# A change to a kernel

A Trainium2 kernel in Tile. Each change is traced through the code before it is run; then its result is given, and at the end why.

## The inputs

From the reference program:

~~~python
D_MODEL = 1024
BATCH = 1
SEQ = 512
DEPTH = 2
N_MIXERS = 3
ROPE_THETA = 500000.0
NORM_EPS = 1e-6
BLOCK = 128
NEG_INF = -1e30
SWA_HEADS = 16
SWA_KV_HEADS = 4
SWA_HEAD_DIM = D_MODEL // SWA_HEADS
SWA_GROUP = SWA_HEADS // SWA_KV_HEADS
SWA_WINDOW = 128
SWA_ROT = SWA_HEAD_DIM // 4
RWKV_HEAD_DIM = 64
RWKV_HEADS = D_MODEL // RWKV_HEAD_DIM
RWKV_DECAY_LORA = 64
RWKV_A_LORA = 64
RWKV_GATE_LORA = 160
RWKV_GN_EPS = 64e-5
MLA_HEADS = 16
MLA_NOPE = 64
MLA_ROPE = 32
MLA_V = 64
MLA_Q_LORA = 384
MLA_KV_LORA = 256
FFN_DIM = 2816
CONV_WIDTH = 3
F32 = jnp.float32
DEPTH_2 = 1
N_MEM = 256
A_HEADS = 4
A_HEAD_DIM = 64
A_V_DIM = 2 * A_HEAD_DIM
B_GROUPS = ((128, 1), (512, 4), (2048, 16))
B_HEADS_PER_GROUP = 4
B_HEAD_DIM = 128
C_HEADS = 4
C_HEAD_DIM = 128
N_BRANCHES = 3
BRANCH_WIDTH = 512
D_FF = -(-8 * D_MODEL // (3 * 256)) * 256
Q_BLOCK = 128
EPS = 1e-6
ALIBI_MAX_BIAS = 8.0
A_QK_COLS = A_HEADS * 2 * A_HEAD_DIM
A_V_COLS = A_HEADS * A_V_DIM
D_IN = sum(IN_SIZES)
def setup_inputs(seed=0):
    out = dict(first_inputs(seed))
    for name, value in second_inputs(seed + 1).items():
        if name != "x":
            out[name + "_2"] = value
    return out
def setup_inputs(seed=0):
    import zlib
    import numpy as np
    out = dict(_drawn_inputs(seed))
    spreads = {}
    factors = {'swa_q_gain': 6.419,
     'swa_k_gain': 5.587,
     'swa_sinks': 8.0,
     'rwkv_w1': 4.434,
     'rwkv_w2': 4.402,
     'rwkv_lnx_b': 7.229,
     'norm_mix_2': 4.928,
     'b_gate_2': 8.0,
     'a_q_norm_2': 8.0,
     'a_k_norm_2': 8.0,
     'a_lambda_q2_2': 44.368,
     'a_lambda_k2_2': 200.0,
     'a_subln_2': 29.43,
     'b_q_norm_2': 8.0,
     'b_k_norm_2': 8.0,
     'mem_norm_2': 8.0,
     'c_q_norm_2': 8.0,
     'c_k_norm_2': 8.0,
     'norm_ffn_2': 5.373}
    for name, (base, spread) in spreads.items():
        noise = np.random.default_rng([zlib.crc32(name.encode()), seed]).standard_normal(out[name].shape)
        drawn = base * np.exp(spread * noise) if base else spread * noise
        out[name] = __import__('jax').numpy.asarray(drawn.astype(out[name].dtype))
    for name, factor in factors.items():
        out[name] = (out[name] * factor).astype(out[name].dtype)
    return out
~~~

## The kernel

This version passes the check below. Parts that the changes do not touch are left out, as marked.

~~~python
from contextlib import ExitStack, contextmanager
import concourse.bass as bass
import concourse.tile as tile
import numpy as np
from concourse import mybir
F32 = mybir.dt.float32
F32R = mybir.dt.float32r
AF = mybir.ActivationFunctionType
ALU = mybir.AluOpType
AX = mybir.AxisListType
PSUM = bass.MemoryType.PSUM
P = 128
T = 512
D = 1024
KB = D // P
NT = T // P
FF = 2816
FB = FF // P
EPS = 1e-6
class Builder:
    def __init__(self, tc, ctx, ap, blocks=33):
        self.tc, self.nc, self.ap = tc, tc.nc, ap
        self.dp = ctx.enter_context(tc.tile_pool(name="drm", bufs=1, space=bass.MemoryType.DRAM))
        self.bp = ctx.enter_context(tc.tile_pool(name="blk", bufs=blocks))
        self.cp = ctx.enter_context(tc.tile_pool(name="cst", bufs=1))
        self.flip, self.dram, self.mem = 0, {}, None
    def blk(self, dt=F32, shape=None):
        return self.bp.tile(shape or [P, T], dt, name="b", tag="b")
    @contextmanager
    def phase(self, name, blocks, weights=True, **banks):
        self.nph = blocks
        with ExitStack() as st:
            def pool(tag, **kw):
                return st.enter_context(self.tc.tile_pool(name=name + tag, bufs=1, reuse_waits="tile", **kw))
            if weights:
                self.wp = pool("w")
            self.ph = pool("")
            if banks:
                st.enter_context(self.psum(name, **banks))
            yield
    @contextmanager
    def psum(self, name, **banks):
        self.banks = banks
        with self.tc.tile_pool(name=name + "p", bufs=1, reuse_waits="tile", space=PSUM) as self.pp:
            yield
    def pb(self, dt=F32):
        return self.ph.tile([P, T], dt, name="pb", tag="pb", bufs=self.nph)
    def lin(self):
        return self.bank("lin")
    def bank(self, tag):
        return self.pp.tile([P, T], F32, name=tag, tag=tag, bufs=self.banks[tag])
    def acc(self):
        return self.bank("acc")
    def att(self):
        return self.bank("att")
    def po(self):
        return self.bank("po")
    def sml(self, n, tag="s", bufs=None, dt=F32):
        return self.ph.tile([P, n], dt, name=tag, tag=f"{tag}{n}", bufs=bufs or 4)
    def const(self, name, dt=F32, pool=None):
        shape = list(self.ap[name].shape)
        t = (pool or self.cp).tile(shape, dt, name=name, tag=name)
        self.nc.sync.dma_start(out=t, in_=self.ap[name])
        return t
    def weights(self, src):
        nc = self.nc
        n = src.shape[-1]
        raw = self.wp.tile([P, 1024], F32, name="raw", tag="raw", bufs=4)
        nc.sync.dma_start(out=raw[:, :n], in_=src)
        wh = self.wp.tile([P, 1024], F32R, name="wh", tag="wh", bufs=2)
        wl = self.wp.tile([P, 1024], F32R, name="wl", tag="wl", bufs=2)
        nc.scalar.activation(wh[:, :n], raw[:, :n], AF.Copy)
        nc.vector.tensor_tensor(out=wl[:, :n], in0=raw[:, :n], in1=wh[:, :n].bitcast(F32), op=ALU.subtract)
        return wh, wl
    def split(self, src, h=None, l=None):
        nc = self.nc
        if h is None:
            h, l = self.blk(F32R), self.blk(F32R)
        nc.scalar.activation(h, src, AF.Copy)
        nc.vector.tensor_tensor(out=l, in0=src, in1=h.bitcast(F32), op=ALU.subtract)
        return h, l
    def mm3(self, ps, wh, wl, xh, xl, start, stop, shared=False):
        mm = self.nc.tensor.matmul
        mm(ps, lhsT=wh, rhs=xh, start=start, stop=False, skip_group_check=shared)
        mm(ps, lhsT=wh, rhs=xl, start=False, stop=False, skip_group_check=shared)
        mm(ps, lhsT=wl, rhs=xh, start=False, stop=stop, skip_group_check=shared)
    def lin_block(self, src, hs, nt=T):
        kb = len(hs)
        ps = self.lin()
        for k0 in range(0, kb, 8):
            k1 = min(kb, k0 + 8)
            wh, wl = self.weights(src[:, k0 * P:k1 * P])
            for k in range(k0, k1):
                c = slice((k - k0) * P, (k - k0 + 1) * P)
                self.mm3(ps[:, :nt], wh[:, c], wl[:, c], hs[k][0], hs[k][1], k == 0, k == kb - 1)
        return ps
    def lin_tok(self, src, hs, cols, nt=NT, t0=0):
        steps = self.tok_steps(src, hs, cols, nt, t0)
        while True:
            try:
                next(steps)
            except StopIteration as end:
                return end.value
    def tok_steps(self, src, hs, cols, nt=NT, t0=0):
        kb = len(hs)
        step = 1024 // cols
        per = T // cols
# ... lines 108 to 121 left out
    class Norm:
        def __init__(self, b, gain, parts=True):
            self.b, self.gain, self.hs, self.sum, self.parts = b, gain, [], None, parts
        def feed(self, x):
# ... lines 126 to 138 left out
            else:
                s = b.blk()
                nc.vector.tensor_tensor(out=s, in0=self.sum, in1=sq, op=ALU.add)
                self.sum = s
        def rows(self):
            b, nc = self.b, self.b.nc
            ps = b.acc()
            nc.tensor.matmul(ps, lhsT=b.ones, rhs=self.sum, start=True, stop=True)
            return b.rsqrt(ps, 1.0 / D, b.eps, b.blk())
        def cols(self):
            b, nc = self.b, self.b.nc
            ps = b.acc()
            for t in range(NT):
                nc.tensor.matmul(ps[:, t:t + 1], lhsT=self.sum[:, t * P:(t + 1) * P], rhs=b.ones[:, 0:1],
                                 start=True, stop=True)
            return b.rsqrt(ps[:, :NT], 1.0 / D, b.eps, b.sml(NT, "rc", 2))
    def rsqrt(self, src, scale, bias, out):
        self.nc.scalar.activation(out, src, AF.Ln, scale=scale, bias=bias)
        self.nc.scalar.activation(out, out, AF.Exp, scale=-0.5)
        return out
    def log_exp(self):
        self.tc.keep_in_program_order(self.nc.scalar.preload_act_table_set("natural_log_exp_and_others"))
    def evac(self, out, in_):
        self.flip ^= 1
        if self.flip:
            self.nc.scalar.activation(out, in_, AF.Copy)
        else:
            self.nc.vector.tensor_copy(out, in_)
    def setup(self):
        nc = self.nc
        self.ident = self.const("c_ident")
        self.ones = self.cp.tile([P, P], F32, name="ones", tag="ones")
        nc.vector.memset(self.ones, 1.0)
        self.epst = self.cp.tile([P, 1], F32, name="epst", tag="epst")
# ... lines 173 to 180 left out
    def v(self, name):
        o, n = VEC[name]
        return self.vec[:, o:o + n]
    def swa(self, norm):
# ... lines 185 to 189 left out
        gq = self.ph.tile([P, 64], F32, name="gq", tag="gq")
# ... lines 191 to 193 left out
        nsink = self.ph.tile([P, 16], F32, name="nsink", tag="nsink")
        nc.vector.tensor_scalar(nsink, sinks, -1.0, None, op0=ALU.mult)
        kT = [self.ph.tile([P, 4, T], F32R, name=f"swa_k{i}", tag=f"swa_k{i}") for i in range(2)]
        vt = [self.ph.tile([P, 256], F32, name="v", tag="v", bufs=4) for _ in range(NT)]
        def begin(ps, t):
            raw = self.pb()
            nc.scalar.activation(raw[:, :256], ps, AF.Copy, scale=rc[:, t:t + 1])
            sq = self.pb()
            nc.scalar.activation(sq[:, :256], raw[:, :256], AF.Square)
            ss = self.sml(4, "ss", 6)
            nc.vector.tensor_reduce(ss, sq[:, :256].rearrange("p (h d) -> p h d", d=64), axis=AX.X, op=ALU.add)
            self.rsqrt(ss, 1.0 / 64, self.eps, ss)
            return raw, ss
        def heads(raw, ss, t, g):
# ... lines 208 to 214 left out
            t4 = self.sml(128, "rt", 4).rearrange("p (f h d) -> p f h d", f=4, d=8)
            for f, (u, w) in enumerate(((a, cs), (bb, sn), (bb, cs), (a, sn))):
                nc.vector.tensor_tensor(out=t4[:, f], in0=u, in1=w, op=ALU.mult)
            nc.vector.tensor_tensor(out=a, in0=t4[:, 0], in1=t4[:, 1], op=ALU.subtract)
            nc.vector.tensor_tensor(out=bb, in0=t4[:, 2], in1=t4[:, 3], op=ALU.add)
            return n3
        def keys(t, raw, ss):
            kn = heads(raw, ss, t, gk)[:, :, None, :].to_broadcast([P, 4, 2, 64])
            kd = [self.pb(F32R).rearrange("p (h two d) -> p h two d", two=2, d=64) for _ in range(2)]
            nc.scalar.activation(kd[0], kn, AF.Copy)
            nc.vector.tensor_tensor(out=kd[1], in0=kn, in1=kd[0].bitcast(F32), op=ALU.subtract)
            for i in range(2):
                ps = self.acc()
                for j in range(4):
                    nc.tensor.transpose(ps[:, j * P:(j + 1) * P], kd[i][:, j].rearrange("p two d -> p (two d)").bitcast(F32),
                                        self.ident)
                self.evac(kT[i][:, :, t * P:(t + 1) * P], ps.rearrange("p (h t) -> p h t", t=P))
        qT = {}
        def queries(g, t, raw, ss):
            qn = heads(raw, ss, t, gq)
            q = self.pb(F32R)
            q4 = q.rearrange("p (h two d) -> p h two d", two=2, d=64)
            nc.scalar.activation(q4[:, :, 0], qn, AF.Copy)
            nc.vector.tensor_tensor(out=q4[:, :, 1], in0=qn, in1=q4[:, :, 0].bitcast(F32), op=ALU.subtract)
            return g, t, q
        def stack(g, t, q):
            ps = self.acc()
            for j in range(4):
                nc.tensor.transpose(ps[:, j * P:(j + 1) * P], q[:, j * P:(j + 1) * P].bitcast(F32), self.ident)
            qT[g, t] = self.blk(F32R)
            self.evac(qT[g, t], ps)
        groups = [(i, kvh) for kvh in range(4) for i in range(NT)]
        def window(i):
            lo, hi = max(0, i - 1), min(NT, i + 2)
            return lo, hi - lo
        def scores(i, kvh):
            lo, nb = window(i)
            res = []
            for j in range(4):
                ps = self.att()
                for m in range(2):
                    nc.tensor.matmul(ps[:, :nb * P], lhsT=qT[kvh, i][:, j * P:(j + 1) * P],
                                     rhs=kT[m][:, kvh, lo * P:(lo + nb) * P], start=m == 0, stop=m == 1)
                res.append(ps)
            return res
        def softmax(i, kvh, ps):
# ... lines 261 to 265 left out
            for j in range(4):
                s = self.pb() if kvh < 2 else self.blk()
                nc.vector.tensor_tensor_reduce(out=s[:, :w], in0=ps[j][:, :w], in1=mk, scale=1.0, scalar=-3e38,
                                               op0=ALU.add, op1=ALU.max, accum_out=mx[:, j:j + 1])
                sc.append(s)
# ... lines 271 to 283 left out
        def turn(i, kvh, sc, den):
            lo, nb = window(i)
            pts = []
            for kb in range(nb):
                ps = self.acc()
                for j in range(4):
                    nc.tensor.transpose(ps[:, j * P:(j + 1) * P], sc[j][:, kb * P:(kb + 1) * P], self.ident)
                pt = self.pb()
                self.evac(pt, ps)
                pts.append(pt)
            return pts, den
        def values(i, kvh, pts, den):
            lo, nb = window(i)
            po = self.acc()
            for j in range(4):
                for kb in range(nb):
                    nc.tensor.matmul(po[:, j * 64:(j + 1) * 64], lhsT=pts[kb][:, j * P:(j + 1) * P],
                                     rhs=vt[lo + kb][:, kvh * 64:(kvh + 1) * 64], start=kb == 0, stop=kb == nb - 1)
            ot = self.pb()
            nc.vector.tensor_tensor(
                out=ot[:, :256].rearrange("p (h d) -> p h d", d=64),
                in0=po[:, :256].rearrange("p (h d) -> p h d", d=64),
                in1=den[:, :, None].to_broadcast([P, 4, 64]), op=ALU.mult)
            return (ot,)
        def finish(i, kvh, ot):
            if i == 0:
                oT.extend((self.pb(F32R), self.pb(F32R)) for _ in range(2))
            ps = self.acc()
            for j in range(2):
                nc.tensor.transpose(ps[:, j * P:(j + 1) * P], ot[:, j * P:(j + 1) * P], self.ident)
            for j in range(2):
                h, l = oT[2 * kvh + j]
                c = slice(i * P, (i + 1) * P)
                nc.scalar.activation(h[:, c], ps[:, j * P:(j + 1) * P], AF.Copy)
                nc.vector.tensor_tensor(out=l[:, c], in0=ps[:, j * P:(j + 1) * P], in1=h[:, c].bitcast(F32),
                                        op=ALU.subtract)
        oT = []
        def project(part):
            nonlocal rc
            ps = yield from self.tok_steps(ap["swa_w"][part], norm.hs, 256)
            if part == 4:
                rc = norm.cols()
            if part == 5:
                for t in range(NT):
                    nc.scalar.activation(vt[t], ps[t], AF.Copy, scale=rc[:, t:t + 1])
            else:
                todo[part] = [(t, *begin(ps[t], t)) for t in range(NT)]
        def run(steps):
            for _ in steps:
                pass
        todo, rc = {}, None
        with self.psum("swa1", lin=2, att=3, acc=3):
# ... lines 336 to 347 left out
            stages = ((2, turn), (3, values), (4, finish))
            got, last = {}, None
            for n in range(len(groups) + stages[-1][0]):
                g, i = divmod(n, NT)
                if i == 0:
                    steps = project(g + 2) if g < 2 else iter(())
                    if last:
                        stack(*last)
                    last = None
                if n < len(groups):
                    got[n] = softmax(*groups[n], scores(*groups[n]))
                if last:
                    stack(*last)
                last = queries(g + 1, *todo[g + 1][i]) if g < 3 else None
                for back, stage in stages:
                    m = n - back
# ... lines 364 to 369 left out
    def project(self, src, hs, norm, perm=False):
        def order(t):
            return t.rearrange("p (i r) -> p r i", r=4) if perm else t
        for n in range(KB):
            ps = self.lin_block(src[n], hs)
            x = self.blk()
            self.nc.vector.tensor_tensor(out=x.rearrange("p (r i) -> p r i", r=4) if perm else x, in0=order(self.x[n]),
                                         in1=order(ps), op=ALU.add)
            self.x[n] = x
            if norm is not None:
                norm.feed(x)
    def rwkv_front(self, norm):
        nc, ap = self.nc, self.ap
        C = 64
        NC = T // C
        self.log_exp()
        rb = norm.rows()
        bones = self.const("c_rw_bones", pool=self.ph)
        rst = self.const("c_rw_rst", pool=self.ph)
        oka = self.ph.tile([P, KB], F32, name="oka", tag="oka")
# ... lines 390 to 394 left out
        def mix(i, get=self.pb):
            hs = []
            for n in range(KB):
                if len(hp) == n:
                    h = self.ph.tile([P, T + 2], F32, name="h", tag="h", bufs=KB)
                    nc.gpsimd.memset(h[:, 0:1], 0.0)
                    nc.gpsimd.memset(h[:, T + 1:T + 2], 0.0)
                    nc.vector.scalar_tensor_tensor(out=h[:, 1:T + 1], in0=self.x[n], scalar=g[:, n:n + 1], in1=rb,
                                                   op0=ALU.mult, op1=ALU.mult)
                    s = self.ph.tile([P, T], F32, name="xx", tag="xx", bufs=KB)
                    nc.vector.tensor_tensor(out=s, in0=h[:, 0:T], in1=h[:, 2:T + 2], op=ALU.add)
                    nc.vector.scalar_tensor_tensor(out=s, in0=s, scalar=0.5, in1=h[:, 1:T + 1], op0=ALU.mult,
                                                   op1=ALU.subtract)
                    self.spill("x", n, self.x[n])
                    hp.append(h)
                    xx.append(s)
                m = self.blk()
                nc.vector.scalar_tensor_tensor(out=m, in0=xx[n], scalar=mu[:, i * KB + n:i * KB + n + 1],
                                               in1=hp[n][:, 1:T + 1], op0=ALU.mult, op1=ALU.add)
                hs.append(self.split(m, get(F32R), get(F32R)))
            return hs
        def block(name, p, hs, keep=True):
            t = self.blk()
            self.evac(t, self.lin_block(ap[f"rw_{name}"][p], hs))
            if keep:
                self.spill(name, p, t)
            return t
        def padded():
            return self.ph.tile([P, NC, C + 1], F32, name="cp", tag="cp", bufs=3)
        for _ in self.mem or self.memory():
            pass
        hs = mix(0)
        self.x = [None] * KB
        def first(i, name, j, func):
            ps = self.lin_block(ap[f"rw_{name}1"][j], low[i])
            if func is not None:
                t = self.blk()
                nc.scalar.activation(t, ps, func)
                ps = t
            return self.split(ps)
        low = {1: mix(1), 4: mix(4, self.blk)}
        for p in (0, 1, 2):
            block("r", p, hs)
        zw = first(1, "w", 0, AF.Tanh)
        low[5] = mix(5)
        for p in (3, 4):
            block("r", p, hs)
        za = first(4, "a", 0, None)
        for p in (5, 6, 7):
            block("r", p, hs)
        sg = [first(5, "g", j, AF.Sigmoid) for j in range(2)]
        hk = mix(2)
        hv = None
        def low_rank(p):
            col = slice(p, p + 1)
            a = []
            for d in range(2):
                wh, wl = self.weights(ap["rw_l2"][d][p])
                for i, (n, z) in enumerate((("w", zw), ("a", za))):
                    ps = self.lin()
                    self.mm3(ps, wh[:, i * P:(i + 1) * P], wl[:, i * P:(i + 1) * P], z[0], z[1], True, True)
                    bias = self.v(n + "0")[:, d * KB + p:d * KB + p + 1]
                    if i:
                        a.append(self.blk())
                        nc.scalar.activation(a[d], ps, AF.Sigmoid, bias=bias)
                    else:
                        t, cp = padded(), padded()
                        nc.vector.memset(t[:, :, 0:1], 0.0)
                        nc.scalar.activation(t[:, :, 1:], ps.rearrange("p (c t) -> p c t", t=C), AF.Sigmoid, bias=bias)
                        nc.vector.tensor_tensor_scan(out=cp.rearrange("p c t -> p (c t)"), data0=rst,
                                                     data1=t.rearrange("p c t -> p (c t)"), initial=0.0,
                                                     op0=ALU.mult, op1=ALU.add)
                        if d:
                            nc.vector.tensor_tensor(out=t, in0=cp[:, :, C:].to_broadcast([P, NC, C + 1]), in1=cp,
                                                    op=ALU.subtract)
                            cp = t
                        self.spill(f"c{d}", p, cp.rearrange("p c t -> p (c t)"))
            t = self.blk()
            self.evac(t, self.lin_block(ap["rw_g2"][p], sg))
            self.spill("g", p, t)
            k = block("k", p, hk, False)
            sq = self.blk()
            nc.scalar.activation(sq, k, AF.Square, scale=self.v("k_k")[:, col])
            ps = self.acc()
            nc.tensor.matmul(ps, lhsT=bones, rhs=sq, start=True, stop=True)
            nc.vector.tensor_scalar(sq, ps, 1e-24, None, op0=ALU.max)
            return k, sq, a
        def keys(p, k, sq, a):
            col = slice(p, p + 1)
            self.rsqrt(sq, 1.0, 0.0, sq)
            kk = self.blk()
            nc.vector.scalar_tensor_tensor(out=kk, in0=k, scalar=self.v("k_k")[:, col], in1=sq, op0=ALU.mult,
                                           op1=ALU.mult)
            self.spill("kk", p, kk)
            for d in range(2):
                b = self.blk()
                nc.vector.tensor_tensor(out=b, in0=kk, in1=a[d], op=ALU.mult)
                self.spill(f"b{d}", p, b)
                nc.scalar.activation(a[d], a[d], AF.Identity, scale=ka[:, col], bias=oka[:, col])
                nc.vector.tensor_tensor(out=a[d], in0=a[d], in1=k, op=ALU.mult)
                self.spill(f"k{d}", p, a[d])
            r = self.fetch("r", p)
            nc.vector.tensor_tensor(out=sq, in0=a[0], in1=a[1], op=ALU.add)
            nc.vector.scalar_tensor_tensor(out=r, in0=r, scalar=self.v("r_k")[:, col], in1=sq, op0=ALU.mult,
                                           op1=ALU.mult)
            ps = self.acc()
            nc.tensor.matmul(ps, lhsT=bones, rhs=r, start=True, stop=True)
            t = block("v", p, hv)
            nc.vector.tensor_tensor(out=r, in0=t, in1=ps, op=ALU.mult)
            self.spill("bonus", p, r)
        todo = []
        for p in range(0, KB, 2):
            done, todo = todo, [(n, *low_rank(n)) for n in (p, p + 1)]
            hv = hv or mix(3)
            self.log_exp()
            for t in done:
                keys(*t)
        for t in todo:
            keys(*t)
    def spill(self, name, p, t):
        if name not in self.dram:
            self.dram[name] = self.dp.tile([KB, P, t.shape[-1]], F32, name=f"{name}d")
        self.nc.sync.dma_start(out=self.dram[name][p], in_=t)
    def fetch(self, name, p, t=None):
        t = self.blk() if t is None else t
        self.nc.sync.dma_start(out=t, in_=self.dram[name][p])
        return t
    def rwkv_scan(self):
        nc, ap = self.nc, self.ap
        C = 64
        NC = T // C
        CD = float(np.exp(-0.5))
        masks = self.const("c_rw_mask", pool=self.ph)
        bones = self.const("c_rw_bones", pool=self.ph)
        cent = self.const("c_rw_cent", pool=self.ph)
        gne = self.ph.tile([P, 1], F32, name="gne", tag="gne")
        nc.vector.memset(gne, 64e-5)
        self.log_exp()
        def c3(t):
            return t.rearrange("p (c t) -> p c t", t=C)
        def lane():
            return self.ph.tile([P, 32, 32], F32, name="lane", tag="lane", bufs=3)
        def prepare(p, q, at):
            kk, r = self.fetch("kk", p), self.fetch("r", p)
            res = []
            for d in range(2):
                e = self.ph.tile([P, NC, C + 1], F32, name="cp", tag="cp", bufs=3)
                self.fetch(f"c{d}", p, e.rearrange("p c t -> p (c t)"))
                b, k = (self.fetch(f"{n}{d}", p) for n in "bk")
                ei, ee = (e[:, :, 1:], e[:, :, :C]) if d == 0 else (e[:, :, :C], e[:, :, 1:])
                iv = self.pb()
                nc.scalar.activation(c3(iv), ei, AF.Exp, scale=CD)
                nc.scalar.activation(e, e, AF.Exp, scale=-CD)
                dc = self.ph.tile([P, NC], F32, name="dc", tag="dc", bufs=8)
                nc.vector.tensor_copy(dc, e[:, :, C if d == 0 else 0])
                ar = [self.pb(), self.pb()]
                bk = [self.pb(), self.pb()]
                ro, ao = (0, C) if d == 0 else (C, 0)
                def put(tiles, off, i0, i1, scalar=None):
                    for h in range(2):
                        o = tiles[h].rearrange("p (c x) -> p c x", x=2 * C)[:, :, off:off + C]
                        s = slice(h * 4, h * 4 + 4)
                        if scalar is None:
                            nc.vector.tensor_tensor(out=o, in0=i0[:, s], in1=i1[:, s], op=ALU.mult)
                        else:
                            nc.vector.scalar_tensor_tensor(out=o, in0=i0[:, s], scalar=scalar, in1=i1[:, s],
                                                           op0=ALU.mult, op1=ALU.mult)
                put(ar, ro, c3(r), ei)
                put(ar, ao, c3(kk), ee, -1.0)
                put(bk, ao, c3(b), c3(iv))
                put(bk, ro, c3(k), c3(iv))
                for h in range(2):
                    ps = [self.acc() for j in range(2)]
                    for c in range(4):
                        s = slice(c * P, (c + 1) * P)
                        for j in range(2):
                            nc.tensor.matmul(ps[j][:, s], lhsT=bk[h][64 * j:64 * j + 64, s],
                                             rhs=ar[h][64 * j:64 * j + 64, s], start=True, stop=True)
                    for j in range(2):
                        nc.vector.tensor_tensor(
                            out=at[d][h][:, (q * 2 + j) * 4:(q * 2 + j) * 4 + 4, :],
                            in0=ps[j].rearrange("p (c x) -> p c x", x=P),
                            in1=masks[:, d, None, :].to_broadcast([P, 4, P]), op=ALU.mult)
                bt = []
                for h in range(2):
                    ps = self.acc()
                    for c in range(4):
                        s = slice(c * P, (c + 1) * P)
                        nc.tensor.transpose(ps[:, s], bk[h][:, s], self.ident)
                    t = self.blk()
                    nc.scalar.activation(t, ps, AF.Copy)
                    bt.append(t)
                res.append([ar, bt, None, dc])
            return res
        def values(res, v):
            uvs = [[], []]
            for h in range(2):
                ps = self.acc()
                vv = self.blk()
                nc.scalar.activation(vv.rearrange("p (c a t) -> p c a t", a=2, t=C),
                                     c3(v)[:, h * 4:h * 4 + 4, None, :].to_broadcast([P, 4, 2, C]), AF.Copy)
                for c in range(4):
                    s = slice(c * P, (c + 1) * P)
                    nc.tensor.transpose(ps[:, s], vv[:, s], self.ident)
                for d in range(2):
                    t = self.blk()
                    vo, uo = (0, C) if d == 0 else (C, 0)
                    nc.gpsimd.memset(t[uo:uo + C, :], 0.0)
                    nc.scalar.activation(t[vo:vo + C, :], ps[vo:vo + C, :], AF.Copy)
                    uvs[d].append(t)
            for d in range(2):
                res[d][2] = uvs[d]
        def invert(at):
            quads = [(1, 0), (1, 32), (0, 64), (0, 96)]
            lo, hi = slice(0, 64), slice(64, 128)
            X = lane()
            for d, o in quads:
                for h in range(2):
                    nc.scalar.activation(X[o:o + 32, h * 16:h * 16 + 16, :], at[d][h][o:o + 32, :, o:o + 32], AF.Copy)
            L = lane()
            nc.vector.transpose(out=L[hi], in_=X[hi].rearrange("p m t -> p t m"))
            nc.vector.transpose(out=L[lo].rearrange("p i j -> p j i"), in_=X[lo].rearrange("p m t -> p t m"))
            X = lane()
            nc.vector.tensor_copy(X, L)
            nc.vector.memset(X.rearrange("p i j -> p (i j)")[:, 0:1024:33], 1.0)
            for j in range(1, 31):
                n = 31 - j
                tmp = self.ph.tile([P, 256], F32, name="tmp", tag="tmp", bufs=2)[:, :n * j].rearrange("p (n j) -> p n j", j=j)
# ... lines 623 to 626 left out
            for d, o in ((0, 64), (1, 32)):
                x = X[o:o + 32]
                nc.vector.transpose(out=et[o:o + 32].rearrange("p m s -> p s m"),
                                    in_=x.rearrange("p i j -> p j i") if d == 0 else x)
            E = lane()
            nc.vector.transpose(out=E[hi].rearrange("p m t -> p t m"), in_=X[hi])
# ... lines 633 to 635 left out
            for h in range(2):
# ... lines 637 to 641 left out
                                         rhs=et[a:a + 32, h * 16 + m, :], start=True, stop=True)
                for d in range(2):
                    b = spec[d][1]
                    nc.scalar.activation(q[b:b + 32, h * 16:h * 16 + 16, :],
                                         ps[b:b + 32].rearrange("p (m x) -> p m x", x=32), AF.Copy)
            for h in range(2):
                ps = self.bank("chn")
                for m in range(16):
                    for d in range(2):
                        a, b = spec[d]
                        nc.tensor.matmul(ps[a:a + 32, m * 32:(m + 1) * 32], lhsT=q[b:b + 32, h * 16 + m, :],
                                         rhs=E[b:b + 32, h * 16 + m, :], start=True, stop=True)
                for d in range(2):
                    a, b = spec[d]
                    nc.scalar.activation(at[d][h][a:a + 32, :, b:b + 32],
                                         ps[a:a + 32].rearrange("p (m x) -> p m x", x=32), AF.Copy)
                for d, o in quads:
                    nc.scalar.activation(at[d][h][o:o + 32, :, o:o + 32], E[o:o + 32, h * 16:h * 16 + 16, :], AF.Copy)
        def chain(g, prep, at):
            st, ys = {}, []
            for q in range(2):
                values(prep[q], self.fetch("v", 2 * g + q))
                ys.append(self.bank("yt"))
                for d in range(2):
                    s = self.ph.tile([P, P], F32, name="st", tag="st", bufs=8)
                    nc.gpsimd.memset(s, 0.0)
                    st[q, d] = s
            js = [slice(0, 64), slice(64, 128)]
            rows = [(slice(0, C), slice(C, P)), (slice(C, P), slice(0, C))]
            def mm(out, lhsT, rhs, start=False):
                nc.tensor.matmul(out, lhsT=lhsT, rhs=rhs, start=start, stop=True, skip_group_check=True)
            def copy(q, out, in_, scale=None):
                if q == 0:
                    nc.scalar.activation(out, in_, AF.Copy, scale=1.0 if scale is None else scale)
                elif scale is None:
                    nc.vector.tensor_copy(out, in_)
                else:
                    nc.vector.tensor_scalar(out, in_, scale, None, op0=ALU.mult)
            def before(step, q):
                b = self.bank("chn")
                ops = []
                for d in range(2):
                    ar, bt, uv, dc = prep[q][d]
                    c = step if d == 0 else NC - 1 - step
                    h, c4 = c // 4, c % 4
                    ops.append((ar[h][:, c4 * P:c4 * P + P], bt[h][:, c4 * P:c4 * P + P],
                                uv[h][:, c4 * P:c4 * P + P], dc[:, c:c + 1], st[q, d],
                                [at[d][h][:, (q * 2 + j) * 4 + c4] for j in range(2)],
                                ys[q][:, c * C:(c + 1) * C], b[:, (2 + d) * P:(3 + d) * P], *rows[d]))
                for j in range(2):
                    for ar, bt, uv, dc, s, m, y, n, rr, aa in ops:
                        mm(b[aa, js[j]], m[j][:, aa], uv[:, js[j]], start=j == 0)
                return b, ops
            cur = [before(0, q) for q in range(2)]
            for step in range(NC):
                last = step == NC - 1
                nxt = []
                for q in range(2):
                    b, ops = cur[q]
                    if step:
                        for ar, bt, uv, dc, s, m, y, n, rr, aa in ops:
                            mm(b[aa, 0:P], ar[:, aa], s)
                    if not last:
                        for ar, bt, uv, dc, s, m, y, n, rr, aa in ops:
                            mm(n, self.ident, s)
                    w = self.ph.tile([P, P], F32, name="w", tag="w", bufs=4)
                    copy(q, w, b[:, 0:P])
                    if step:
                        for ar, bt, uv, dc, s, m, y, n, rr, aa in ops:
                            mm(y, s, ar[:, rr])
                    for j in range(2):
                        for ar, bt, uv, dc, s, m, y, n, rr, aa in ops:
                            mm(b[aa, P + 64 * j:P + 64 * j + 64], m[j][aa, aa], w[aa, js[j]])
                    for ar, bt, uv, dc, s, m, y, n, rr, aa in ops:
                        copy(q, uv[aa], b[aa, P:2 * P])
                    if not last:
                        for ar, bt, uv, dc, s, m, y, n, rr, aa in ops:
                            for j in range(2):
                                mm(n[js[j], js[j]], bt[:, js[j]], uv[:, js[j]])
                        for ar, bt, uv, dc, s, m, y, n, rr, aa in ops:
                            copy(q, s, n, dc)
                        nxt.append(before(step + 1, q))
                    for d, (ar, bt, uv, dc, s, m, y, n, rr, aa) in enumerate(ops):
                        for j in range(2):
                            mm(y[js[j]], uv[:, js[j]], m[j][:, rr], start=not step and d == 0)
                cur = nxt
            return ys
        def finish(p, y):
            col = slice(p, p + 1)
            g, v = self.fetch("g", p), self.fetch("bonus", p)
            yt, sq = self.blk(), self.blk()
            nc.scalar.activation(yt, y, AF.Copy)
            ps = self.acc()
            nc.tensor.matmul(ps, lhsT=cent, rhs=yt, start=True, stop=True)
            nc.scalar.activation(yt, ps, AF.Copy)
            nc.scalar.activation(sq, yt, AF.Square)
            ps = self.acc()
            nc.tensor.matmul(ps, lhsT=bones, rhs=sq, start=True, stop=True)
            self.rsqrt(ps, 1.0 / 64, gne, sq)
            nc.vector.tensor_tensor(out=yt, in0=yt, in1=sq, op=ALU.mult)
            nc.scalar.activation(yt, yt, AF.Identity, scale=self.v("lnx_w")[:, col], bias=self.v("lnx_b")[:, col])
            nc.vector.tensor_tensor(out=yt, in0=yt, in1=v, op=ALU.add)
            nc.vector.tensor_tensor(out=yt, in0=yt, in1=g, op=ALU.mult)
            self.spill("z", p, yt)
        ats, prep = {}, {}
        def ready(g, q):
            if q == 0:
                ats[g] = [[self.ph.tile([P, 16, P], F32, name="at", tag="at", bufs=8) for h in range(2)]
                          for d in range(2)]
            prep[g, q] = prepare(2 * g + q, q, ats[g])
# ... lines 752 to 754 left out
        for g in range(4):
            ys = chain(g, [prep[g, 0], prep[g, 1]], ats[g])
            if g < 3:
                for q in range(2):
                    ready(g + 1, q)
                invert(ats[g + 1])
            for q in range(2):
                finish(2 * g + q, ys[q])
    def rwkv_out(self, norm):
        zs = [self.split(self.fetch("z", n), self.pb(F32R), self.pb(F32R)) for n in range(KB)]
        self.x = [self.fetch("x", n) for n in range(KB)]
        self.project(self.ap["rw_o"], zs, norm)
    def conv_ffn(self, i, norm):
        nc, ap = self.nc, self.ap
        self.log_exp()
        rb = norm.rows()
        gs = []
        cw = self.v(f"conv{i}")
        def conv(ps, n):
            u = self.ph.tile([P, T + 2], F32, name="u", tag="u", bufs=3)
            nc.gpsimd.memset(u[:, 0:1], 0.0)
            nc.gpsimd.memset(u[:, T + 1:T + 2], 0.0)
            nc.vector.tensor_tensor(out=u[:, 1:T + 1], in0=ps, in1=rb, op=ALU.mult)
            a = self.blk()
            o = 4 * n
            nc.scalar.activation(a, u[:, 0:T], AF.Identity, scale=cw[:, o:o + 1], bias=cw[:, o + 3:o + 4])
            for s in (1, 2):
                nc.vector.scalar_tensor_tensor(out=a, in0=u[:, s:s + T], scalar=cw[:, o + s:o + s + 1], in1=a,
                                               op0=ALU.mult, op1=ALU.add)
            return a
# ... lines 785 to 790 left out
        return gs
    def head_norm(self, ps, rows, ones, dim, gain, out, n=T):
        nc = self.nc
        raw = self.blk()
        if rows is None:
            nc.vector.tensor_copy(raw[:, :n], ps)
        else:
            nc.vector.tensor_tensor(out=raw[:, :n], in0=ps, in1=rows[:, :n], op=ALU.mult)
        sq = self.blk()
        nc.scalar.activation(sq[:, :n], raw[:, :n], AF.Square)
# ... lines 801 to 805 left out
    def memory(self):
        nc, ap = self.nc, self.ap
        N = 256
        g = self.v("mem_norm")
        hs, total = [], None
        for n in range(0, KB, 2):
# ... lines 812 to 814 left out
            nc.scalar.activation(sq, raw, AF.Square)
            if total is None:
                total = sq
            else:
                nc.vector.tensor_tensor(out=total, in0=total, in1=sq, op=ALU.add)
            h, l = self.blk(F32R), self.blk(F32R)
            for j in range(2):
                c = slice(j * N, (j + 1) * N)
                nc.scalar.activation(h[:, c], raw[:, c], AF.Copy, scale=g[:, n + j:n + j + 1])
                nc.vector.scalar_tensor_tensor(out=l[:, c], in0=raw[:, c], scalar=g[:, n + j:n + j + 1],
                                               in1=h[:, c].bitcast(F32), op0=ALU.mult, op1=ALU.subtract)
                hs.append((h[:, c], l[:, c]))
        ps = self.acc()
        for j in range(2):
            nc.tensor.matmul(ps[:, :N], lhsT=self.ones, rhs=total[:, j * N:(j + 1) * N], start=j == 0, stop=j == 1)
        rows = self.blk()
        self.rsqrt(ps[:, :N], 1.0 / D, self.eps, rows[:, :N])
        ps = self.acc()
        for t in range(2):
# ... lines 834 to 838 left out
        for h in range(4):
            ps = self.lin_block(ap["mem_k"][h], hs, N)
            if h % 2 == 0:
                k = self.blk()
            self.head_norm(ps[:, :N], rows, self.ones, 128, self.v("c_k"), k[:, h % 2 * N:h % 2 * N + N], N)
            if h % 2:
                self.spill("ck", h // 2, k)
            yield
        cv = [self.blk() for _ in range(2)]
        for c in range(2):
            v = self.lin_tok(ap["mem_v"][c], hs, 256, 2)
            for t in range(2):
                nc.scalar.activation(cv[t][:, c * N:(c + 1) * N], v[t], AF.Copy, scale=cols[:, t:t + 1])
            yield
        for t in range(2):
            self.spill("cv", t, cv[t])
    def softmax(self, parts):
        nc = self.nc
        m = self.sml(1, "m", 6)
        if parts[0][1] is None:
            (ps, _, out), = parts
            nc.vector.tensor_reduce(m, ps, axis=AX.X, op=ALU.max, negate=True)
            src = [ps]
        else:
            top = -3e38
            for ps, bias, out in parts:
                t = self.sml(1, "mt", 6)
                nc.vector.tensor_tensor_reduce(out=out, in0=ps, in1=bias, scale=1.0, scalar=top, op0=ALU.add,
                                               op1=ALU.max, accum_out=t)
                top = t[:, 0:1]
# ... lines 869 to 871 left out
        for x, (_, _, out) in zip(src, parts):
            s = self.sml(1, "es", 8)
            nc.scalar.activation(out, x, AF.Exp, bias=m, accum_out=s)
            if total is not None:
                nc.vector.tensor_tensor(out=s, in0=s, in1=total, op=ALU.add)
            total = s
        return total
    def values(self, po, p, vs):
        nc = self.nc
        nb = len(vs)
        pts = []
        for b0 in range(0, nb, 4):
            b1 = min(nb, b0 + 4)
            ps = self.acc()
            for b in range(b0, b1):
                nc.tensor.transpose(ps[:, (b - b0) * P:(b - b0 + 1) * P],
                                    p[b] if isinstance(p, list) else p[:, b * P:(b + 1) * P], self.ident)
            t = self.pb()
            self.evac(t[:, :(b1 - b0) * P], ps[:, :(b1 - b0) * P])
            pts += [t[:, j * P:(j + 1) * P] for j in range(b1 - b0)]
        for b in range(nb):
            nc.tensor.matmul(po, lhsT=pts[b], rhs=vs[b], start=b == 0, stop=b == nb - 1)
    def mixers(self, norm):
        nc, ap = self.nc, self.ap
        self.log_exp()
        rows, cols = norm.rows(), norm.cols()
        hs = norm.hs
        bones = self.const("c_rw_bones", pool=self.ph)
        row = self.const("r_b2", pool=self.ph)
        gq = self.ph.tile([P, 3], F32, name="gq2", tag="gq2")
        nc.vector.tensor_scalar(gq[:, 0:1], self.v("a_q"), 0.125, None, op0=ALU.mult)
        for j, n in enumerate(("b_q", "c_q")):
            nc.vector.tensor_scalar(gq[:, 1 + j:2 + j], self.v(n), float(128 ** -0.5), None, op0=ALU.mult)
        lam = self.ph.tile([P, 4], F32, name="lam", tag="lam")
        junk = self.ph.tile([P, 64], F32, name="junk", tag="junk")
# ... lines 907 to 914 left out
        sub = self.ph.tile([P, 1], F32, name="sub", tag="sub")
# ... lines 916 to 918 left out
        def project(name, n, ones, dim, gain):
            out = self.pb()
            return self.head_norm(self.lin_block(ap[name][n], hs), rows, ones, dim, gain, out)
        def emit(g, o, r, gain=None):
            ps = self.acc()
            for h in range(4):
                nc.tensor.transpose(ps[:, h * P:(h + 1) * P], o[:, h * P:(h + 1) * P], self.ident)
            for h in range(4):
                nc.scalar.activation(outs[g][h][:, r * P:(r + 1) * P], ps[:, h * P:(h + 1) * P], AF.Copy,
                                     scale=1.0 if gain is None else gain)
        def b4(t):
            return t[:, :, None].to_broadcast([P, 4, P])
        def h4(t):
            return t.rearrange("p (h d) -> p h d", d=P)
# ... lines 933 to 950 left out
        for c in range(2):
            v = self.lin_tok(ap["w_av"][c], hs, 256)
            for t in range(NT):
                nc.scalar.activation(av[t][:, c * 256:(c + 1) * 256], v[t], AF.Copy, scale=cols[:, t:t + 1])
        def diff(r):
            po = self.po()
            den = self.sml(4, "dn", 6)
            for h in range(4):
# ... lines 959 to 961 left out
                for c in range(2):
                    ps = self.att()
                    cs = slice(64 * c, 64 * c + 64)
                    nc.tensor.matmul(ps, lhsT=aq[h][cs, r * P:(r + 1) * P], rhs=ak[h][cs, :], start=True, stop=True)
                    p = self.pb()
# ... lines 967 to 984 left out
        def windows(h):
            q = [project("w_bq", 3 * h + g, self.ones, 128, gq[:, 1:2]) for g in range(3)]
            k = [project("w_bk", 3 * h + g, self.ones, 128, self.v("b_k")) for g in range(3)]
            vs = []
            for t2 in range(2):
                v = self.lin_tok(ap["w_bv"][h], hs, 384, 2, 2 * t2)
                for t in range(2):
                    o = self.pb()
                    nc.scalar.activation(o[:, :384], v[t], AF.Copy, scale=cols[:, 2 * t2 + t:2 * t2 + t + 1])
                    vs.append(o)
            return q, k, vs
        def dilated(h, q, k, vs, r):
# ... lines 997 to 1010 left out
            o = self.ph.tile([P, P], F32, name="bo", tag="bo", bufs=2)
# ... lines 1012 to 1021 left out
        return outs, rows
    def gates(self, norm, outs, rows):
        nc, ap = self.nc, self.ap
        os = [[self.split(t, self.pb(F32R), self.pb(F32R)) for t in g] for g in outs]
# ... lines 1026 to 1044 left out
        rows = norm.rows()
# ... lines 1046 to 1054 left out
VEC = {}
def _pack_fm(w):
    k, n = w.shape
    return np.ascontiguousarray(w.reshape(k // P, P, n // P, P).transpose(2, 1, 0, 3).reshape(n // P, P, k))
def _pack_tok(w, cols):
    k, n = w.shape
    return np.ascontiguousarray(w.reshape(k // P, P, n // cols, cols).transpose(2, 1, 0, 3).reshape(n // cols, P, -1))
def _fm(v):
    return v.reshape(-1, P).T
def _pack(inp):
# ... lines 1065 to 1069 left out
    def add(name, arr):
        VEC[name] = (sum(x.shape[1] for x in vec), arr.shape[1])
        vec.append(arr)
# ... lines 1073 to 1081 left out
        add(n, np.concatenate([_fm(m) for m in a[f"rwkv_{n}"][0]], axis=1))
# ... lines 1083 to 1104 left out
    o["c_rw_rst"] = np.tile((np.arange(T // 64 * 65) % 65 != 0).astype(np.float32)[None], (P, 1))
    for n in ("mem_norm", "norm_mix", "norm_ffn", "b_gate"):
        add(n, _fm(a[n + "_2"][0]))
    for n in ("a_q", "a_k"):
        add(n, _fm(np.tile(a[n + "_norm_2"][0], 2)))
# ... lines 1110 to 1118 left out
    def by_head(w):
        return w.reshape(D, 3, 4, P).transpose(0, 2, 1, 3).reshape(D, -1)
# ... lines 1121 to 1123 left out
    o["r_b2"] = np.tile(np.concatenate([a[f"a_lambda_{n}_2"][0] for n in ("q1", "k1", "q2", "k2")])[None], (P, 1))
# ... lines 1125 to 1149 left out
    o["r_swa"] = np.tile(r[None], (P, 1))
# ... lines 1151 to 1161 left out
    def gain(i):
        names = {"f": "norm_ch0", "g": "norm_ch1", "b": "norm_mix", "h": "norm_ffn", "a": "norm_tok0", "r": "norm_tok1"}
        if i >= len(stages):
            return None
        return b.Norm(b, b.v(names[stages[i]]), parts=stages[i] != "r")
# ... lines 1167 to 1176 left out
        elif s in "fg":
# ... lines 1178 to 1205 left out
def kernel(**inputs):
# ... lines 1207 to 1210 left out
    ap = {k: nc.dram_tensor(f"in_{k}", v.shape, F32, kind="ExternalInput").ap() for k, v in arrays.items()}
    out = nc.dram_tensor("out_x", (P, KB * T), F32, kind="ExternalOutput").ap()
# ... lines 1213 to 1219 left out
~~~

## The check

Each version is built for the chip and then run in the instruction-level simulator with its race detector on. The run must end, and the outputs must be finite and agree with the reference within bounds. A version can fail by a data race, a semaphore race, a deadlock, NaN or inf, wrong values, a read of memory that it has not written, or a refusal by the build. The simulator fills memory that was never written with NaN and refuses most reads of bytes that still belong to an earlier tile. Tile gives a tile its slot at its first write; tiles of one tag take their slots in the order in which the code first writes them, while other ready work may be reordered; a deadlock over slots is found when the kernel is built.

## Change 1, to the kernel above

~~~diff
--- before.py
+++ after.py
@@ -439,12 +439,12 @@
         low[5] = mix(5)
         for p in (3, 4):
             block("r", p, hs)
+        sg = [first(5, "g", j, AF.Sigmoid) for j in range(2)]
+        hk = mix(2)
         za = first(4, "a", 0, None)
         for p in (5, 6, 7):
             block("r", p, hs)
-        sg = [first(5, "g", j, AF.Sigmoid) for j in range(2)]
-        hk = mix(2)
-        hv = None
+        hv = mix(3)
         def low_rank(p):
             col = slice(p, p + 1)
             a = []
@@ -505,7 +505,6 @@
         todo = []
         for p in range(0, KB, 2):
             done, todo = todo, [(n, *low_rank(n)) for n in (p, p + 1)]
-            hv = hv or mix(3)
             self.log_exp()
             for t in done:
                 keys(*t)
@@ -577,6 +576,9 @@
                             in1=masks[:, d, None, :].to_broadcast([P, 4, P]), op=ALU.mult)
                 bt = []
                 for h in range(2):
+                    for c in range(4):
+                        s = slice(c * P, (c + 1) * P)
+                        nc.scalar.activation(bk[h][:, s], bk[h][:, s], AF.Copy, scale=dc[:, h * 4 + c:h * 4 + c + 1])
                     ps = self.acc()
                     for c in range(4):
                         s = slice(c * P, (c + 1) * P)
@@ -663,20 +665,16 @@
                 values(prep[q], self.fetch("v", 2 * g + q))
                 ys.append(self.bank("yt"))
                 for d in range(2):
-                    s = self.ph.tile([P, P], F32, name="st", tag="st", bufs=8)
-                    nc.gpsimd.memset(s, 0.0)
-                    st[q, d] = s
+                    st[q, d] = self.ph.tile([P, C], F32, name="st", tag="st", bufs=8)
             js = [slice(0, 64), slice(64, 128)]
             rows = [(slice(0, C), slice(C, P)), (slice(C, P), slice(0, C))]
             def mm(out, lhsT, rhs, start=False):
                 nc.tensor.matmul(out, lhsT=lhsT, rhs=rhs, start=start, stop=True, skip_group_check=True)
-            def copy(q, out, in_, scale=None):
+            def copy(q, out, in_):
                 if q == 0:
-                    nc.scalar.activation(out, in_, AF.Copy, scale=1.0 if scale is None else scale)
-                elif scale is None:
+                    nc.scalar.activation(out, in_, AF.Copy)
+                else:
                     nc.vector.tensor_copy(out, in_)
-                else:
-                    nc.vector.tensor_scalar(out, in_, scale, None, op0=ALU.mult)
             def before(step, q):
                 b = self.bank("chn")
                 ops = []
@@ -687,7 +685,7 @@
                     ops.append((ar[h][:, c4 * P:c4 * P + P], bt[h][:, c4 * P:c4 * P + P],
                                 uv[h][:, c4 * P:c4 * P + P], dc[:, c:c + 1], st[q, d],
                                 [at[d][h][:, (q * 2 + j) * 4 + c4] for j in range(2)],
-                                ys[q][:, c * C:(c + 1) * C], b[:, (2 + d) * P:(3 + d) * P], *rows[d]))
+                                ys[q][:, c * C:(c + 1) * C], b[:, 2 * P + d * C:2 * P + (d + 1) * C], *rows[d]))
                 for j in range(2):
                     for ar, bt, uv, dc, s, m, y, n, rr, aa in ops:
                         mm(b[aa, js[j]], m[j][:, aa], uv[:, js[j]], start=j == 0)
@@ -699,27 +697,29 @@
                 for q in range(2):
                     b, ops = cur[q]
                     if step:
-                        for ar, bt, uv, dc, s, m, y, n, rr, aa in ops:
-                            mm(b[aa, 0:P], ar[:, aa], s)
-                    if not last:
-                        for ar, bt, uv, dc, s, m, y, n, rr, aa in ops:
-                            mm(n, self.ident, s)
+                        for j in range(2):
+                            for ar, bt, uv, dc, s, m, y, n, rr, aa in ops:
+                                mm(b[aa, js[j]], ar[js[j], aa], s[js[j]])
                     w = self.ph.tile([P, P], F32, name="w", tag="w", bufs=4)
                     copy(q, w, b[:, 0:P])
                     if step:
-                        for ar, bt, uv, dc, s, m, y, n, rr, aa in ops:
-                            mm(y, s, ar[:, rr])
+                        for j in range(2):
+                            for d, (ar, bt, uv, dc, s, m, y, n, rr, aa) in enumerate(ops):
+                                mm(y[js[j]], s[js[j]], ar[js[j], rr])
                     for j in range(2):
                         for ar, bt, uv, dc, s, m, y, n, rr, aa in ops:
                             mm(b[aa, P + 64 * j:P + 64 * j + 64], m[j][aa, aa], w[aa, js[j]])
                     for ar, bt, uv, dc, s, m, y, n, rr, aa in ops:
                         copy(q, uv[aa], b[aa, P:2 * P])
                     if not last:
+                        for j in range(2):
+                            for ar, bt, uv, dc, s, m, y, n, rr, aa in ops:
+                                mm(n[js[j]], bt[:, js[j]], uv[:, js[j]])
                         for ar, bt, uv, dc, s, m, y, n, rr, aa in ops:
-                            for j in range(2):
-                                mm(n[js[j], js[j]], bt[:, js[j]], uv[:, js[j]])
-                        for ar, bt, uv, dc, s, m, y, n, rr, aa in ops:
-                            copy(q, s, n, dc)
+                            if step:
+                                nc.vector.scalar_tensor_tensor(out=s, in0=s, scalar=dc, in1=n, op0=ALU.mult, op1=ALU.add)
+                            else:
+                                copy(1, s, n)
                         nxt.append(before(step + 1, q))
                     for d, (ar, bt, uv, dc, s, m, y, n, rr, aa) in enumerate(ops):
                         for j in range(2):
~~~

### Trace

1. The hunks, in order.
- Hunk 1, `rwkv_front`: `sg` and `hk = mix(2)` move ahead of `za` and `block("r", 5..7)`; `hv = mix(3)` is built before `low_rank`. Tags `pb`, `b`, `lin`, `raw`, `wh`, `wl`.
- Hunk 2: the late `hv = hv or mix(3)` goes.
- Hunk 3, `prepare`: `bk[h]` is scaled in place by `dc` before its transposes.
- Hunk 4, `chain`: `st` becomes `[P, 64]`, no memset; `copy` loses `scale`.
- Hunk 5: `n` becomes 64 columns of the `chn` bank, at 256 and 320.
- Hunk 6: state matmuls split by head `j` on 64 partitions; the identity matmul into `n` goes; the state update becomes a VectorE instruction.

2. Live `pb` tiles in `rwkv_front`, passing code. Each `mix` with `get=self.pb` takes 8 × 2 = 16 tiles. `hs = mix(0)` holds 16 until `block("r", 7, hs)`. `mix(1)` adds 16, freed by `zw`. `mix(5)` adds 16, so 32 are live. `mix(4, self.blk)` goes to tag `b`. `mix(2)` comes after r7, when `hs` is free, and after `sg`. `mix(3)` comes while `hk` is live and `low[5]` is dead. The peak is 32.

3. The same count after the change. Does `hk = mix(2)` need a third set? At that line `hs` is live (16), because `block("r", p, hs)` for p = 5, 6, 7 is written later. `low[5]` has its last readers in `sg = [first(5, "g", j, ...)]`, which now stands on the line before. `sg` needs `lin`, weights and `blk` tiles only, no `pb`. So the 16 slots of `low[5]` come back and `hk` takes them: 16 + 16 = 32. At `hv = mix(3)`, `hs` has had its last reader in r7, so `hk` + `hv` = 32. `low_rank` and `keys` take no `pb` tile. The size of the pool is in left-out lines, but the peak does not exceed the 32 that step 2 shows the pool holds.

4. A cycle through first writes? `mix(2)` writes `m` (tag `b`), then `h`, `l` (tag `pb`). The later tiles of tag `b` (`za`, the `t` of r5 to r7) wait behind the `m` of `mix(2)`. Each `m` is freed by its split, which waits only on `sg`'s matmuls, written earlier. `mix(3)`'s splits wait on r7's matmuls, also earlier. Every wait points backwards in program order, so no cycle forms.

5. Tag `b`, default `blocks=33`. New at `mix(2)`: `low[4]` (16) is still live, since `za` comes later, with `zw` (2), `sg` (4) and one `m`: 23. During `sg`, one `t` stands in place of `m`. The passing code already held 16 + 2 + `t` + 2 = 21 at `za`. In the new order `za` gives 16 + 2 + 4 + 2 = 24. What `memory()` keeps is spilled. 24 fits 33; the constructor call is left out.

6. Hunk 3, order and value. `dc` is written by `tensor_copy(dc, e[:, :, C if d == 0 else 0])` above; column `h * 4 + c` runs 0..7, inside `[P, 8]`. The score matmuls read unscaled `bk[h]` earlier in program order; Tile tracks that write-after-read. `bk` has channels on partitions, so the scale is per key channel and per chunk. Old update: `s = dc * (s + bt^T uv)`, with `dc` on the partitions of `n`, which are the columns of `bt`, the key channels. New: `s * dc + (dc * bk) uv`. The two agree. `bt` has no other reader. A Copy with a pointer scale on ScalarE is an SBUF-to-SBUF fp32 operation.

7. State layout. The old `s` was block diagonal, since only `n[js[j], js[j]]` received products. The new `s[js[j]]` holds head j's 64 × 64 block. `mm(n[js[j]], bt[:, js[j]], uv[:, js[j]])` has K = 128, output partitions 64j..64j+63, 64 columns. `mm(b[aa, js[j]], ar[js[j], aa], s[js[j]])` has both operands starting at partition 64j; `mm(y[js[j]], s[js[j]], ar[js[j], rr])` likewise. Shapes and products match the old blocks.

8. First read of `s` without the memset. At step 0 both `if step` blocks are skipped and `copy(1, s, n)` writes all 128 partitions before step 1 reads. `n` is fully written by j = 0 and j = 1. At step 7 nothing updates `s`. The tag `st` needs 4 of 8 slots. The update reads `s` and `dc` from SBUF at partition 0 and one PSUM input, which is legal.

9. Written bits of `n`. In `before`, j = 0 has `start=True` for `aa` = 64..127 (d = 0) and 0..63 (d = 1). The Trainium skill, PSUM — Partial Sum Buffer, states that such a matmul clears the bits of the whole bank on the quadrants it writes, and that a later matmul overwrites where bits are clear. Columns 256..383 are first touched by the `n` matmuls, which overwrite. The state matmuls on columns 0..127 accumulate onto what `before` wrote, as intended. The bits of `y` follow the unchanged start at step 0.

10. Row tiles in the state matmuls. At step 1, q = 0, TensorE gets four matmuls into bank `b`:
- j = 0, d = 0: rows 0..63, output partitions 64..127, columns 0..63.
- j = 0, d = 1: rows 0..63, output partitions 0..63, columns 0..63.
- j = 1, d = 0: rows 64..127, output partitions 64..127, columns 64..127.
- j = 1, d = 1: rows 64..127, output partitions 0..63, columns 64..127.

The first and third come from different row tiles and write the same bank and the same quadrants 2 and 3; the second and fourth do so on quadrants 0 and 1. The same PSUM page states that different row tiles cannot access one bank at the same time, that software must synchronise them, and that such writes into one bank and quadrant raise a collision. The Trainium skill, TensorE: Matmul & The Clock Gate, states that matmuls in distinct row groups run concurrently, a few nanoseconds apart. What orders them? Both read `s` and `ar` and write disjoint columns; Tile gives two TensorE instructions queue order only, which does not cover row tiles. No wait lies between them. The old form used K = 128 here and had no such pair.

11. The other row-tile pairs. `mm(b[aa, P + 64 * j:...], m[j][aa, aa], w[aa, js[j]])` pairs row tile `aa` with output partitions `aa`, so the two row tiles write different quadrants. The new `y[js[j]]` matmuls pair row tile j with output partitions `js[j]`, again disjoint quadrants. Only the pairs of step 10 cross row tile and quadrant.

12. Weighing. Slot counts stay within 32 `pb` and 33 `b`, so a build deadlock is not expected. The arithmetic agrees and no unwritten byte is read. The fault left is the unsynchronised pair of step 10, met at step 1 of `chain` for g = 0 and at every step up to 7, on every schedule. It is forecast to fail as a PSUM bank conflict, reported by the race detector; a pass remains possible only if that pair goes unflagged.

Verdict before the run: it fails with a data race (chance of passing: 30 in 100).

### Result

The version failed with a data race.

~~~text
PsumBankConflict: PSUM bank conflict (core 0): PE WRITE(chn_8576) and the earlier PE WRITE(chn_8576) both use PSUM bank 3, partitions 64-95, and nothing orders them: the earlier instruction is PE instruction #4306 and engine PE is only synchronized with PE instructions through #4291. PSUM collision: two Tensor Engine matmuls from different row tiles (stationary operands at SBUF partitions 0 and 64, tiling mode 64x64) write the same PSUM bank quadrant (partitions 64-127 and 64-127) without ordering. The PE array runs different row tiles of one tiling mode concurrently; on trn2 this is NRT error 1004 (PSUM_COLLISION) at 4 or more fp32 columns per matmul and silently wrong sums at 1-2 columns.
Prior Instruction I-8608 :  PE Matmult wait:S[DVE_49]>=1223 out=[dt.float32@chn_8576_set+32768:[[512, 64], [1, 64]]] in=[dt.float32@st_8519_set:[[64, 64], [1, 64]], dt.float32@pb_7961_set+192:[[512, 64], [1, 64]]] start_tensor_calc=False stop_tensor_calc=True tile_size=(64, 64) tile_position=(0, 64) 
Current Instruction I-8610 :  PE Matmult out=[dt.float32@chn_8576_set+32832:[[512, 64], [1, 64]]] in=[dt.float32@st_8519_set+4096:[[64, 64], [1, 64]], dt.float32@pb_7961_set+32960:[[512, 64], [1, 64]]] start_tensor_calc=False stop_tensor_calc=True tile_size=(64, 64) tile_position=(64, 64) 
~~~

## Trying a fix

Step 10 found this. I-8608 and I-8610, tile positions (0, 64) and (64, 64), are its first and third matmuls, head 0 and head 1 of d = 0 in chn_8576. Copying w by head between them supplies the missing wait and keeps the 64-column state.

~~~diff
--- before.py
+++ after.py
@@ -697,10 +697,10 @@
                 for q in range(2):
                     b, ops = cur[q]
-                    if step:
-                        for j in range(2):
+                    w = self.ph.tile([P, P], F32, name="w", tag="w", bufs=4)
+                    for j in range(2):
+                        if step:
                             for ar, bt, uv, dc, s, m, y, n, rr, aa in ops:
                                 mm(b[aa, js[j]], ar[js[j], aa], s[js[j]])
-                    w = self.ph.tile([P, P], F32, name="w", tag="w", bufs=4)
-                    copy(q, w, b[:, 0:P])
+                        copy(q, w[:, js[j]], b[:, js[j]])
                     if step:
                         for j in range(2):
~~~

The head 0 copy waits for its matmuls, and head 1's matmuls must wait for that copy, since another engine has read their bank; so the row tiles are ordered. The head 1 copy likewise stands before the `m[j][aa, aa]` matmuls. Both halves of `w` are written, and no slot or bank is added. The risk is a wait placed by bytes instead of by bank, or a later fault that the first one hid. Chance of passing: 84 in 100.

The patched version passed the check.

The pass confirms that a copy between the two heads' matmuls gives the detector the order it asked for, and that the 64-column state and its update give right values; the patched version was not run on a chip. This cures the fault. It gives up the overlap of the two row tiles and makes one copy of `w` into two. The 128-row matmul of the kernel above would also do, with a block-diagonal `s`.

## Why change 1 failed

The rule comes from the Trainium skill, PSUM — Partial Sum Buffer: matmuls from different row tiles of one tiling mode must not write one bank and quadrant without a wait or an explicit drain between them. The message shows that queue order does not count as one. Before the change, `mm(b[aa, 0:P], ar[:, aa], s)` used all 128 rows, one matmul per direction, so there was no second row tile.

On a chip, the split matmuls write 64 fp32 columns each, and the skill gives error 1004 from 4 columns up.

The trace in hindsight. Step 10 decided it, and its account of the first and third matmuls holds. One count in step 5 is off: `first(4, "a", 0, None)` takes no `t`, so counted as for the new order the passing code holds 16 + 2 + 2 = 20 tiles of tag `b` at `za`, not 21; the step's conclusion stands.

The result settles step 12's doubt: the race detector flags the pair. Reaching the simulator shows that the build found no slot cycle, where steps 3 and 5 rested on left-out pool sizes.

The patched version keeps the whole change, and only fills `w` in two copies, the first of them between the two heads' state matmuls. Its pass bears out steps 6 to 9 in the simulator, the state without a memset included, and step 11's clearance of the split `y[js[j]]` matmuls.

Step 11's last sentence claims too much, as it leaves out at least one group: the state matmuls against the later `m[j][aa, aa]` matmuls. For d = 0, head 0's state matmul is in row tile 0 and the later one in row tile 64, with the same quadrants of `b`. The copies into `w` stand between them, in the failing version too.

To carry over. When a full-row matmul is split into 64-row pieces, list row tile, bank and output partitions for each piece. Two pieces from different row tiles of one tiling mode that write the same bank and quadrant collide even on disjoint columns, unless a wait, an explicit drain or a separate bank parts them.
